# A change to a kernel

A Trainium2 kernel in Tile for eight cores. Each change is traced through the code before it is run; then its result is given, and at the end why.

## The inputs

From the reference program:

~~~python
D_MODEL = 1024
BATCH = 1
SEQ = 256
DEPTH = 2
GRID_W = 64
CTX_LEN = 256
MLA_HEADS = 8
MLA_NOPE = 64
MLA_ROPE = 32
MLA_V = 64
MLA_Q_LORA = 256
MLA_KV_LORA = 128
MLA_SCALE = (MLA_NOPE + MLA_ROPE) ** -0.5
NA_HEADS = 4
NA_HEAD_DIM = 64
NA_WIN_R = 8
NA_WIN_C = 16
NA_COL_BLOCK = 16
NA_KEY_COLS = 32
NA_SCALE = NA_HEAD_DIM ** -0.5
FT_GROUPS = 4
FT_GROUP_DIM = 64
N_EXPERTS = 16
N_GROUPS = 4
EXPERTS_PER_GROUP = N_EXPERTS // N_GROUPS
TOP_K = 2
EXPERT_FF = 256
ROPE_THETA = 10000.0
NORM_EPS = 1e-6
Q_BLOCK = 128
NEG_INF = -1e30
N_BRANCH = 3
MLA_WIDTH = MLA_HEADS * MLA_V
NA_WIDTH = NA_HEADS * NA_HEAD_DIM
FT_WIDTH = FT_GROUPS * FT_GROUP_DIM
IN_SPLITS = (MLA_Q_LORA, MLA_KV_LORA, MLA_ROPE, NA_WIDTH, NA_WIDTH, NA_WIDTH, FT_WIDTH)
IN_WIDTH = sum(IN_SPLITS)
kernel_name = 'hybrid_mla_natten_fnet_groupmoe_block'
_drawn_inputs = setup_float32
def setup_float32(seed: int = 0) -> dict:
    key = jax.random.key(0)
    ks = jax.random.split(key, 32)
    cnt = [0]
    def nrm(shape, scale):
        k = ks[cnt[0]]
        cnt[0] += 1
        return jax.random.normal(k, shape, jnp.float32) * scale
    D = D_MODEL
    L = DEPTH
    return {
        'x': nrm((BATCH, SEQ, D), 1.0),
        'c': nrm((BATCH, D), 1.0),
        'ctx': nrm((BATCH, CTX_LEN, D), 1.0),
        'c_ctx': nrm((D,), 1.0),
        'w_ada': nrm((L, D, 6 * D), 0.5 * D ** -0.5),
        'b_ada': nrm((L, 6 * D), 0.02),
        'norm1_g': 1.0 + nrm((L, D), 0.05),
        'norm2_g': 1.0 + nrm((L, D), 0.05),
        'w_in': nrm((L, D, IN_WIDTH), D ** -0.5),
        'q_norm_g': 1.0 + nrm((L, MLA_Q_LORA), 0.05),
        'w_q_up': nrm((L, MLA_Q_LORA, MLA_HEADS * (MLA_NOPE + MLA_ROPE)), MLA_Q_LORA ** -0.5),
        'kv_norm_g': 1.0 + nrm((L, MLA_KV_LORA), 0.05),
        'w_kv_up': nrm((L, MLA_KV_LORA, MLA_HEADS * (MLA_NOPE + MLA_V)), MLA_KV_LORA ** -0.5),
        'na_rpb': nrm((L, NA_HEADS, 2 * NA_WIN_R - 1, 2 * NA_WIN_C - 1), 0.1),
        'w_gate': nrm((L, D, N_BRANCH * D), D ** -0.5),
        'b_gate': nrm((L, N_BRANCH * D), 0.02),
        'w_br_mla': nrm((L, MLA_WIDTH, D), MLA_WIDTH ** -0.5),
        'w_br_na': nrm((L, NA_WIDTH, D), NA_WIDTH ** -0.5),
        'w_br_ft': nrm((L, FT_WIDTH, D), FT_WIDTH ** -0.5),
        'w_out': nrm((L, D, D), D ** -0.5),
        'router_w': nrm((D, N_EXPERTS), D ** -0.5),
        'router_bias': nrm((N_EXPERTS,), 0.01),
        'w_e_gate': nrm((L, N_EXPERTS, D, EXPERT_FF), D ** -0.5),
        'w_e_up': nrm((L, N_EXPERTS, D, EXPERT_FF), D ** -0.5),
        'w_e_down': nrm((L, N_EXPERTS, EXPERT_FF, D), EXPERT_FF ** -0.5),
        'final_norm_g': 1.0 + nrm((D,), 0.05),
    }
def setup_float32(seed=0):
    import zlib
    import numpy as np
    out = dict(_drawn_inputs(seed))
    spreads = {}
    factors = {'q_norm_g': 6.754, 'kv_norm_g': 8.0, 'na_rpb': 8.0, 'b_gate': 5.925}
    for name, (base, spread) in spreads.items():
        noise = np.random.default_rng([zlib.crc32(name.encode()), seed]).standard_normal(out[name].shape)
        drawn = base * np.exp(spread * noise) if base else spread * noise
        out[name] = jnp.asarray(drawn.astype(out[name].dtype))
    for name, factor in factors.items():
        out[name] = (out[name] * factor).astype(out[name].dtype)
    return out
def setup_inputs():
    return {k: jnp.asarray(v).astype(jnp.bfloat16) for k, v in setup_float32(0).items()}
~~~

## The kernel

This version passes the check below. Parts that the changes do not touch are left out, as marked.

~~~python
import math
import numpy as np
import ml_dtypes
import concourse.bass as bass
from concourse import mybir
BF = mybir.dt.bfloat16
F16 = mybir.dt.float16
F32 = mybir.dt.float32
ALU = mybir.AluOpType
ACT = mybir.ActivationFunctionType
AX = mybir.AxisListType
GROUPS = [list(range(8))]
# ... lines 13 to 19 stand in the diff
        "ctx": (None, ALL, None),
        "w_e_gate": (None, ALL, None, None),
        "w_e_up": (None, ALL, None, None),
        "w_e_down": (None, ALL, None, None),
    }
def _consts():
# ... lines 26 to 68 left out
        for e in range(2):
            sel[r, 2 * r + e, e, :] = 0.5
# ... lines 71 to 79 stand in the diff
    nc = tc.nc
# ... lines 81 to 86 stand in the diff
    pf = np.zeros((128, 400), np.float32)
    pf[:, 0:128] = C["ident"]
    pf[:, 128:256] = C["pair64"]
    pf[:, 256:384] = C["pair32"]
    pf[0:64, 384:400] = C["prio"]
    h["pf"] = nc.inline_tensor(pf, name="c_pf")
# ... lines 93 to 101 stand in the diff
            dbg(nc, name, ap)
    with (
        tc.sbuf_pool(name="cst", bufs=1) as cp,
# ... lines 105 to 111 left out
    ):
        def PS(name="mm"):
            return pb.tile([128, 512], F32, tag="mm", name=name)
        def PSS(name="sm"):
            return psm.tile([128, 512], F32, tag="sm", name=name)
# ... lines 117 to 119 left out
        gcnt = [0]
        def gate_on(ap2):
# ... lines 122 to 127 stand in the diff
        wada = {}
        def load_ada(l, part):
            if l not in wada:
                wada[l] = (wp.tile([128, 8, 768], BF, name=f"wada{l}", tag="we" if l else "wada"), wp.tile([1, 768], BF, name=f"bada{l}", tag="bada"))
            w, b = wada[l]
            wv = ins["w_ada"][l].rearrange("(k p) c -> p k c", p=128)
            if part == 0:
                for kk in range(0, 8, 4):
                    SP.dma_start(out=w[:, kk:kk + 4, 0:256], in_=wv[:, kk:kk + 4, bass.ds(pid * 256, 256)])
                SP.dma_start(out=b[:, 0:256], in_=ins["b_ada"][l:l + 1, bass.ds(pid * 256, 256)])
            else:
                SP.dma_start(out=w[:, :, 256:768], in_=wv[:, :, bass.ds(pid * 512 + 2048, 512)])
                SP.dma_start(out=b[:, 256:768], in_=ins["b_ada"][l:l + 1, bass.ds(pid * 512 + 2048, 512)])
# ... lines 141 to 144 left out
        load_ada(0, 0)
        bT = ap_.tile([128, 2], BF, name="badaT")
        S.dma_start(out=bT[:], in_=ins["b_ada"][0, bass.ds(pid * 256, 256)].rearrange("(k p) -> p k", p=128))
# ... lines 148 to 154 stand in the diff
        ident, prio = kpf[:, 0:128], kpf[0:64, 384:400]
        pair = {64: kpf[:, 128:256], 32: kpf[:, 256:384]}
        half_t = cp.tile([128, 2], F32, name="nhalf")
# ... lines 158 to 166 left out
        S.activation(out=th[:], in_=cc_[:], func=ACT.Tanh, scale=0.5)
        sc2 = ap_.tile([128, 8, 2], F32, name="sc_2")
        V.scalar_tensor_tensor(out=sc2[:], in0=th[:], scalar=1.0, in1=cc_[:], op0=ALU.add, op1=ALU.mult)
        V.tensor_scalar(out=sc2[:], in0=sc2[:], scalar1=0.5, scalar2=None, op0=ALU.mult)
        V.tensor_copy(scs[:, :, 0:2], sc2[:])
        V.tensor_tensor(out=scs[:, :, 32:34], in0=sc2[:], in1=scs[:, :, 0:2], op=ALU.subtract)
        sc4 = ap_.tile([128, 8, 4], BF, name="sc4")
        V.tensor_copy(sc4[:, :, 0:2], sc2[:])
        V.tensor_tensor(out=sc4[:, :, 2:4], in0=sc2[:], in1=sc4[:, :, 0:2], op=ALU.subtract)
# ... lines 176 to 178 left out
        def mod_part(l, c0, n, dst):
            w, b = wada[l]
            ps = PS("modps")
            for k in range(8):
                T.matmul(ps[0:64, :n], scs[:, k, :], w[:, k, c0:c0 + n], start=(k == 0), stop=False)
            T.matmul(ps[0:64, :n], onesb[:], b[:, c0:c0 + n], start=False, stop=True)
# ... lines 185 to 216 stand in the diff
            for q in range(4):
# ... lines 218 to 232 stand in the diff
        def gvec(ap1d, C_, NT, nm):
            W = 1024 // C_
            t = ap_.tile([128, W], BF, name=nm, tag=nm)
            src = bass.AP(ap1d.tensor, ap1d.offset, [[W, C_], [0, NT], [1, W]])
# ... lines 237 to 248 stand in the diff
            SP.dma_start(out=qg[:, 2:3], in_=ins["kv_norm_g"][l, :].rearrange("(t p) -> p t", p=128))
            if mid is not None:
                mid()
            qu = wp.tile([128, 2, 8, 128], BF, name=f"qu{l}", tag="qu")
            for t_ in range(2):
                SP.dma_start(out=qu[:, t_, :, 0:96], in_=ins["w_q_up"][l, t_ * 128:t_ * 128 + 128, :].rearrange("p (h e) -> p h e", h=8))
            W["qu"] = qu
            ku = wp.tile([128, 8, 2, 64], BF, name=f"ku{l}", tag="ku")
# ... lines 257 to 277 stand in the diff
                gv = ins["w_gate"][l].rearrange("(k p) c -> p k c", p=128)
                for b in range(3):
                    SP.dma_start(out=wg[:, :, b, :], in_=gv[:, :, bass.ds(pid * 128 + b * 1024, 128)])
                W["wg"] = wg
                bg = wp.tile([128, 3], BF, name=f"bg{l}", tag="bg")
                SP.dma_start(out=bg[:], in_=ins["b_gate"][l].rearrange("(b x) -> x b", b=3)[bass.ds(pid * 128, 128), :])
                W["bg0"] = bg
                return
            wb = wp.tile([128, 8, 128], BF, name=f"wb{l}", tag="wb")
            SP.dma_start(out=wb[0:64, :, :], in_=ins["w_br_mla"][l, :, bass.ds(pid * 128, 128)].rearrange("(h p) c -> p h c", p=64))
            SP.dma_start(out=wb[64:128, 0:4, :], in_=ins["w_br_na"][l, :, bass.ds(pid * 128, 128)].rearrange("(h p) c -> p h c", p=64))
            SP.dma_start(out=wb[64:128, 4:8, :], in_=ins["w_br_ft"][l, :, bass.ds(pid * 128, 128)].rearrange("(h p) c -> p h c", p=64))
            W["wb"] = wb
        def prep_b(l, W, pin):
# ... lines 292 to 312 stand in the diff
        mrT = ap_.tile([128, 8, 2, 2], F32, name="mrT")
        mpA0 = ap_.tile([128, 2, 2], F32, name="mpT")
        mps = PSS("mpsT")
# ... lines 316 to 320 left out
        V.tensor_tensor(out=mpA0[:], in0=mpv[:, :, 0], in1=bT[:].unsqueeze(2).to_broadcast([128, 2, 2]), op=ALU.add)
        V.tensor_tensor(out=mpA0[:], in0=mpv[:, :, 1], in1=mpA0[:], op=ALU.add)
        with tc.collective(replica_groups=GROUPS, shared_outs=[mrT[:]], sems=1) as cc:
            inc = cc.remote_dma_broadcast_einops(mrT[:], mpA0[:], remote_sem=cc.sems[0], repeat="R p h f -> S p R h f")
            cc.wait_inc(cc.sems[0], inc, acquire=[mrT[:]])
# ... lines 326 to 329 left out
        for l in range(2):
            SP.dma_start(out=zt[l * 15:(l + 1) * 15, 64:95], in_=rpf[l, bass.ds(pid // 2, 1)].rearrange("o d c -> (o d) c"))
        def hold0():
            gate_on(mpA0[0:1, 1, 0:2])
# ... lines 334 to 340 stand in the diff
        for l in range(2):
            t = cp.tile([48, 7, 64], BF, name=f"nab{l}")
            src = bass.AP(rpad[:].tensor, rpad[:].offset + l * 1920 + 4 * 128 + 16, [[1, 48], [128, 7], [1, 64]])
            SP.dma_start(out=t[:], in_=src)
            nabm.append(t)
# ... lines 346 to 354 stand in the diff
        SP.dma_start(out=sel[:], in_=h["sel"][bass.ds(pid, 1)].rearrange("o p e c -> (o p) e c"))
        rw = cp.tile([128, 8, 16], BF, name="k_rw")
# ... lines 357 to 367 stand in the diff
            S.activation(out=sq[:, :width], in_=src_ap, func=ACT.Square, accum_out=ss[:])
            ps = PSS("rs")
            T.matmul(ps[:, 0:1], pair[NT], ss[:], start=True, stop=True)
            ms = rp.tile([128, 1], F32, name="ms")
# ... lines 372 to 380 left out
        def transpose_dk(src, NT, width):
            ps = PS("tp")
# ... lines 383 to 393 left out
        def bcast(shape, dt, src, pattern, nm, alltoall=False):
            dst = ap_.tile(shape, dt, name=nm, tag={"r3": "r16", "ro": "r16"}.get(nm.split("_")[0], nm.split("_")[0]))
            with tc.collective(replica_groups=GROUPS, shared_outs=[dst[:]], sems=1) as cc:
                kw = {"rearrange" if alltoall else "repeat": pattern}
                inc = cc.remote_dma_broadcast_einops(dst[:], src, remote_sem=cc.sems[0], **kw)
                cc.wait_inc(cc.sems[0], inc, acquire=[dst[:]])
            return dst
        Xcur = xb
        for l in range(2):
            full = l == 0
            W = Ws[l]
            TT = 512 if full else 256
            r = rstd_of(Xcur[:], 64, 512, f"a{l}")
            nlc = 2 if full else 1
            if l == 0:
                hh = ap_.tile([128, 512], F32, name="hh")
                V.tensor_scalar(out=hh[:], in0=xb[:], scalar1=r[:], scalar2=None, op0=ALU.mult)
                ps = transpose_dk(hh, 64, 512)
# ... lines 412 to 424 left out
            if dbg is not None:
                hdb = ap_.tile([128, 512], F32, name="hdb", tag="r2")
                S.copy(hdb[:], hTf)
# ... lines 428 to 443 stand in the diff
                for dk in range(8):
                    for src in ((hiv, lov) if use_lo else (h16,)):
                        last = dk == 7 and (src is lov or not use_lo)
                        T.matmul(ps_ap, wcols(dk), src[:, dk, :], start=first, stop=last)
                        first = False
# ... lines 449 to 456 left out
            V.tensor_tensor(out=lg_[:], in0=lv, in1=W["qg"][:].unsqueeze(2).to_broadcast([128, 3, 64]), op=ALU.mult)
            sq = ap_.tile([128, 192], F32, name="lsq")
            S.activation(out=sq[:], in_=lat[:, 0:192], func=ACT.Square)
            lhi = rp.tile([128, 192], BF, name="lhi")
            llo = rp.tile([128, 192], BF, name="llo")
            lgf = lg_[:].rearrange("p a t -> p (a t)")
            S.copy(lhi[:], lgf)
# ... lines 464 to 473 stand in the diff
                T.matmul(po[:, 0:1], sq[:, 0:64], inv_n[:, 0:1], start=True, stop=False)
                T.matmul(po[:, 0:1], sq[:, 64:128], inv_n[:, 0:1], start=False, stop=True)
                T.matmul(po[:, 1:2], sq[:, 128:192], inv_n[:, 1:2], start=True, stop=True)
            ms = rp.tile([128, 2], F32, name="lms")
            V.tensor_scalar(out=ms[:], in0=rps[:, 0:2], scalar1=EPS, scalar2=None, op0=ALU.add)
            rt = rp.tile([128, 2], F32, name="lrt")
            G.tensor_tensor(out=rt[:], in0=ms[:], in1=half_t[:], op=ALU.pow)
# ... lines 481 to 486 stand in the diff
            qps = PS("qps")
            for hd in range(8):
                for t_ in range(2):
# ... lines 490 to 510 left out
            G.tensor_tensor(out=kt[64:128, 0, :], in0=kt[64:128, 0, :], in1=kt[64:128, 1, :], op=ALU.add)
            ktb = rp.tile([128, 2, 64], BF, name="ktb")
            G.tensor_copy(ktb[64:128, 0, :], kt[64:128, 0, :])
# ... lines 514 to 539 stand in the diff
            if not full:
# ... lines 541 to 568 stand in the diff
            if not full:
                G.memset(o1[0:64, 256:384], 0.0)
            def keys(prange, c0, lcs):
                a = r1v[prange, c0 // 32:c0 // 32 + 2]
                return a if lcs == 2 else a[:, 1]
            pcnt = [0]
            def softmax(sp, n):
                nm_ = rp.tile([128, 1], F32, name="nmax")
                V.tensor_reduce(out=nm_[:], in_=sp[:, :n], op=ALU.max, axis=AX.X, negate=True)
                P = rp.tile([128, 512], F16, name="P")
                sm = rp.tile([128, 1], F32, name="psum_")
# ... lines 580 to 586 stand in the diff
            def mla_scores(side, qi):
                ncols = 512 if side == 0 else 256
                sp = PS("sps")
                qs = lambda c0: r1v[:, c0 // 32 + side, 4 * qi:4 * qi + 4, :].rearrange("p r t -> p (r t)")
                kk = lambda c0: keys(slice(0, 128), c0, 2 if side == 0 else 1)
# ... lines 592 to 595 left out
            def na_scores(side):
                ncols = 512 if side == 0 else 256
                sp = PS("sps")
                qn = naq[:, side].rearrange("p r j -> p (r j)")
                if side == 0:
# ... lines 601 to 608 stand in the diff
                tpv = tp[:, 0:256].bitcast(F16)
                for k in range(n // 128):
                    T.transpose(tpv[:, k * 128:k * 128 + 128], Pn[:, k * 128:k * 128 + 128], ident16)
                V.tensor_copy(dst, tpv[:, :n].rearrange("p (k q) -> p k q", q=128))
            def pv(PT, side, p0, nq, ocol):
                op_ = PS("ops")
                nk = 4 if side == 0 else 2
                for k in range(nk):
                    lc, rh = (k // 2, k % 2) if side == 0 else (1, k)
                    T.matmul(op_[p0:p0 + 64, 0:nq], vt[:, lc, rh, p0:p0 + 64], PT[:, k, :], start=(k == 0), stop=(k == nk - 1))
                S.copy(o1[p0:p0 + 64, ocol:ocol + nq], op_[p0:p0 + 64, 0:nq])
            def mla_out(side, Pns):
                ncols = 512 if side == 0 else 256
                PT = ap_.tile([128, 4, 256], F16, name="PT")
                for qi in range(2):
                    p_T(Pns[qi], ncols, PT[:, 0:ncols // 128, qi * 128:qi * 128 + 128])
                pv(PT, side, 0, 256, side * 256)
            def na_out(side, Pn):
                ncols = 512 if side == 0 else 256
                PT = ap_.tile([128, 4, 128], F16, name="PTn")
                p_T(Pn, ncols, PT[:, 0:ncols // 128, :])
                pv(PT, side, 64, 128, side * 128)
# ... lines 631 to 637 stand in the diff
            def ft_b(uc):
                fo = PS("fo")
                i_ = 0
                for t_ in range(2):
                    for cs in range(2):
# ... lines 643 to 676 stand in the diff
                for hd in range(4):
                    T.matmul(mbv[:, half], W["wb"][64:128, hd, :], r2[64:128, 2 * hd + half, 0:nlc * 128], start=(hd == 0), stop=(hd == 3))
# ... lines 679 to 689 left out
            NT = 64 if full else 32
            mdt = BF if full else F16
            ms_ = ap_.tile([128, 8, nhl, NT], mdt, name=f"ms_{l}", tag="ms")
            uv = u[:, 0, :TT].rearrange("p (l r j) -> p r l j", l=nlc, r=8)
            msv = ms_[:].rearrange("p r h (l j) -> p r h l j", l=nlc)
            if full:
# ... lines 696 to 698 left out
                for lc in range(2):
                    V.tensor_tensor(out=msv[:, :, 1, lc], in0=uv[:, :, lc], in1=msv[:, :, 0, lc], op=ALU.subtract)
            else:
# ... lines 702 to 713 stand in the diff
            for k in range(8):
                for hl in range(nhl):
# ... lines 716 to 718 left out
            if full:
                Xp = xb[:]
# ... lines 721 to 727 stand in the diff
            hh2 = normmod(X1[:], modB[l][:, 1, :], modB[l][:, 2, :], NT, WD, r)
            h2hi, h2lo = hilo(transpose_dk(hh2, NT, WD), NT)
            r3 = bcast([128, 8, 8, NT], BF, h2hi, "R p k f -> S p R k f", f"r3_{l}")
            lg = PSS("lg")
            for dk in range(8):
                T.matmul(lg[0:NT, 0:16], h2hi[:, dk, :], rw[:, dk, :], start=(dk == 0), stop=False)
                T.matmul(lg[0:NT, 0:16], h2lo[:, dk, :], rw[:, dk, :], start=False, stop=(dk == 7))
# ... lines 735 to 742 stand in the diff
                for w_, pp in ((0, p1), (1, p2)):
# ... lines 744 to 754 stand in the diff
            S.activation(out=th_, in_=lg[0:NT, 0:16], func=ACT.Tanh, scale=0.5)
# ... lines 756 to 777 left out
            msel = sm_t(16, "msel")
# ... lines 779 to 798 left out
            g16 = ap_.tile([16, NT], F16, name=f"g16_{l}", tag="g16")
# ... lines 800 to 805 stand in the diff
                T.matmul(gp[:, :TT], sel[:, e, :], rg[:].rearrange("p r t -> p (r t)"), start=True, stop=True)
                S.copy(gb[:, e, :], gp[:, :TT])
# ... lines 808 to 820 left out
            nt = TT // 128
            mo = ap_.tile([128, CH, nt, WD], BF, name=f"mo_{l}", tag="r2")
            hv = hid[:].rearrange("p k (t x) -> p k t x", x=128)
# ... lines 824 to 833 stand in the diff
                moh = mo[:, n2 * cpw:n2 * cpw + cpw]
                with tc.collective(replica_groups=GROUPS, shared_outs=[rsh], shared_ins=[moh], sems=1) as cc:
# ... lines 836 to 841 stand in the diff
            D(f"X2_{l}", X2[:])
# ... lines 843 to 846 left out
        V.scalar_tensor_tensor(out=ot[:], in0=Xcur[:], scalar=r[:], in1=fg[:], op0=ALU.mult, op1=ALU.mult)
        ro = bcast([128, 8, 256], BF, ot[:], "R p f -> S p R f", "ro")
        ov = out[0].rearrange("(r j) (c n) -> c j r n", r=8, c=4)
        for cq in range(4):
            SP.dma_start(out=ov[cq], in_=ro[cq * 32:cq * 32 + 32])
~~~

## The check

Each version is built for the chip and then run in the instruction-level simulator with its race detector on. The run must end, and the outputs must be finite and agree with the reference within bounds. A version can fail by a data race, a semaphore race, a deadlock, NaN or inf, wrong values, a read of memory that it has not written, or a refusal by the build. The simulator fills memory that was never written with NaN and refuses most reads of bytes that still belong to an earlier tile. Tile gives a tile its slot at its first write; tiles of one tag take their slots in the order in which the code first writes them, while other ready work may be reordered; a deadlock over slots is found when the kernel is built. The race detector takes semaphore waits and drains, with what follows from them, as order. Queue order serves between TensorE's matmuls and transposes, except in the row-tile case below; on another engine it does not order a compute instruction's write after an earlier compute instruction's read, whatever the distance. It also counts as data races, when nothing orders them, two engines on one PSUM bank and 32-partition quadrant, reads included; two matmuls from different row tiles of one tiling mode into one bank and quadrant; and two Pool instructions in which different Q7 cores both read or both write the same 16 partitions, the cores being counted from each operand's start partition. A wait on an engine's compute instruction covers its earlier compute instructions. Most reads of SBUF or PSUM bytes last written under another tensor's name are refused, padding included.

## Change 1, to the kernel above

~~~diff
--- before.py
+++ after.py
@@ -13,7 +13,7 @@
 ALL = ("core_a", "core_b", "hbm")
 EPS = 1e-6
 MLA_SCALE = 96 ** -0.5
-F = 384
+F = 320
 def input_shard_spec():
     return {
         "x": (None, ALL, None),
@@ -71,9 +71,9 @@
     c["sel"] = sel
     prio = np.tile(np.arange(16, 0, -1, dtype=np.float32)[None], (64, 1))
     c["prio"] = prio
-    ms = np.zeros((2, 64), np.float32)
-    ms[0, 0:32] = 1
-    ms[1, 32:64] = 1
+    ms = np.zeros((34, 64), np.float32)
+    ms[[0, 32], 0:32] = 1
+    ms[[1, 33], 32:64] = 1
     c["msel"] = ms
     return c
 def kernel(tc, ins, outs, dbg=None):
@@ -81,6 +81,8 @@
     out = outs[0]
     V, S, G, T, SP = nc.vector, nc.scalar, nc.gpsimd, nc.tensor, nc.sync
     pid = nc.partition_id()
+    hid_ = pid // 2
+    odd = pid % 2
     C = _consts()
     h = {k: nc.inline_tensor(C[k], name="c_" + k) for k in ("rope", "sel")}
     h["maskb"] = nc.inline_tensor(C["mask"].astype(ml_dtypes.bfloat16), name="c_maskb")
@@ -93,9 +95,9 @@
     ph = np.zeros((128, 1376), np.uint16)
     ph[:, 0:128] = C["ident"].astype(np.float16).view(np.uint16)
     ph[:, 128:1152] = C["dft_n"].reshape(128, 1024).view(np.uint16)
-    ph[0:64, 1152:1280] = C["dft_d"].view(np.uint16)
+    ph[64:128, 1152:1280] = C["dft_d"].view(np.uint16)
     ph[0:48, 1280:1312] = C["skew"].astype(ml_dtypes.bfloat16).view(np.uint16)
-    ph[0:2, 1312:1376] = C["msel"].astype(ml_dtypes.bfloat16).view(np.uint16)
+    ph[0:34, 1312:1376] = C["msel"].astype(ml_dtypes.bfloat16).view(np.uint16)
     h["ph"] = nc.inline_tensor(ph.view(np.float16), name="c_ph")
     def D(name, ap):
         if dbg is not None:
@@ -122,6 +124,9 @@
             n = gcnt[0]
             gcnt[0] += 1
             SP.dma_start(out=gscr[:].bitcast(ap2.dtype)[n:n + 1, 0:2], in_=ap2)
+        warm = cp.tile([1, 2], F32, name="warm")
+        V.memset(warm[:], 0.0)
+        S.activation(out=warm[:], in_=warm[:], func=ACT.Tanh)
         cc_ = ap_.tile([128, 8, 2], BF, name="cvec")
         SP.dma_start(out=cc_[:, :, 0], in_=ins["c"][0, :].rearrange("(k p) -> p k", p=128))
         SP.dma_start(out=cc_[:, :, 1], in_=ins["c_ctx"][:].rearrange("(k p) -> p k", p=128))
@@ -148,7 +153,7 @@
         xb = ap_.tile([128, 512], BF, name="xb")
         for ch in range(2):
             for lc, nm in enumerate(("x", "ctx")):
-                S.dma_start(out=xb[ch * 64 + lc * 32: ch * 64 + lc * 32 + 32, :], in_=ins[nm][0, :, ch * 512: ch * 512 + 512])
+                G.dma_start(out=xb[ch * 64 + lc * 32: ch * 64 + lc * 32 + 32, :], in_=ins[nm][0, :, ch * 512: ch * 512 + 512])
         g1T = ap_.tile([128, 8], BF, name="g1T")
         S.dma_start(out=g1T[:], in_=ins["norm1_g"][0, :].rearrange("(k p) -> p k", p=128))
         kpf = cload("pf", [128, 400], F32, S)
@@ -185,32 +190,27 @@
             tmp = ap_.tile([2, 512], F32, name="modtmp")
             S.copy(tmp[:, :n], ps[32:34, :n])
             V.tensor_tensor(out=tmp[:, :n], in0=ps[0:2, :n], in1=tmp[:, :n], op=ALU.add)
-            S.copy(dst[:, 0, :], tmp[:, :n])
-            V.tensor_tensor(out=dst[:, 1, :], in0=tmp[:, :n], in1=dst[:, 0, :], op=ALU.subtract)
-        def mod_send(l, parts, m=None):
-            if m is None:
-                m = ap_.tile([2, 2, 768], BF, name=f"modp{l}", tag="modp")
+            S.copy(dst[0:2], tmp[:, :n])
+            V.tensor_tensor(out=dst[32:34], in0=tmp[:, :n], in1=dst[0:2], op=ALU.subtract)
+        def mod_send(l, parts):
+            n = sum(512 if p_ else 256 for p_ in parts)
+            m = ap_.tile([34, n], BF, name=f"modp{l}")
+            G.memset(m[:], 0.0)
+            o_ = 0
             for p_ in parts:
-                o_ = 256 if p_ else 0
                 w_ = 512 if p_ else 256
-                mod_part(l, o_, w_, m[:, :, o_:o_ + w_])
+                mod_part(l, 256 if p_ else 0, w_, m[:, o_:o_ + w_])
+                o_ += w_
             return m
-        def mod_share(m, dst):
-            with tc.collective(replica_groups=GROUPS, shared_outs=[dst[:]], sems=1) as cc:
-                inc = cc.remote_dma_broadcast_einops(dst[:], m, remote_sem=cc.sems[0], repeat="R p h f -> S p R h f")
-                cc.wait_inc(cc.sems[0], inc, acquire=[dst[:]])
         def mod_bcast_a(d, i_, gv, outt):
             ps = PS("mba")
             for ch in range(2):
                 r0 = 4 * i_ + 2 * ch
-                for hl in range(2):
-                    T.matmul(ps[ch * 64:ch * 64 + 64, :], msl[:], d[:, r0:r0 + 2, hl, :], start=(hl == 0), stop=(hl == 1))
-            if outt is not None:
-                if i_ == 0:
-                    S.copy(outt, ps[:])
-                else:
-                    V.scalar_tensor_tensor(out=outt, in0=ps[:], scalar=1.0, in1=gv, op0=ALU.add, op1=ALU.mult)
-            return ps
+                T.matmul(ps[ch * 64:ch * 64 + 64, :], msl[:], d[:, r0:r0 + 2, :], start=True, stop=True)
+            if i_ == 0:
+                S.copy(outt, ps[:])
+            else:
+                V.scalar_tensor_tensor(out=outt, in0=ps[:], scalar=1.0, in1=gv, op0=ALU.add, op1=ALU.mult)
         def mod_load_b(l, d, g2v):
             n = 512 if l == 0 else 256
             m = ap_.tile([128, 4, n], F32, name=f"modb{l}")
@@ -218,15 +218,15 @@
                 ps = PS("mbb")
                 if l == 0:
                     for ch in range(2):
-                        for hl in range(2):
-                            T.matmul(ps[ch * 64:ch * 64 + 64, :], msl[:], d[:, 2 * q + ch, hl, :], start=(hl == 0), stop=(hl == 1))
+                        T.matmul(ps[ch * 64:ch * 64 + 64, :], msl[:], d[:, 2 * q + ch, :], start=True, stop=True)
                 else:
                     for cq in range(4):
-                        for hl in range(2):
-                            T.matmul(ps[cq * 32:cq * 32 + 32, 0:256], msl[:, 0:32], d[:, 2 * q + cq // 2, hl, (cq % 2) * 256:(cq % 2) * 256 + 256],
-                                     start=(hl == 0), stop=(hl == 1), tile_position=(0, cq * 32))
+                        T.matmul(ps[cq * 32:cq * 32 + 32, 0:256], msl[:, 0:32], d[:, 2 * q + cq // 2, (cq % 2) * 256:(cq % 2) * 256 + 256],
+                                 start=True, stop=True, tile_position=(0, cq * 32))
                 if q == 2:
                     V.scalar_tensor_tensor(out=m[:, q, :], in0=ps[:, :n], scalar=1.0, in1=g2v, op0=ALU.add, op1=ALU.mult)
+                elif q == 0:
+                    S.activation(out=m[:, q, :], in_=ps[:, :n], func=ACT.Copy, scale=0.5)
                 else:
                     S.copy(m[:, q, :], ps[:, :n])
             return m
@@ -237,12 +237,12 @@
             SP.dma_start(out=t[:], in_=src)
             return t
         def load_a(l, W, hold=None, mid=None):
-            w = wp.tile([128, 8, 1440], BF, name=f"win{l}", tag="win")
+            w = wp.tile([128, 8, 416], BF, name=f"win{l}", tag="win")
             wv = ins["w_in"][l].rearrange("(k p) c -> p k c", p=128)
-            for kk in range(0, 8, 2):
-                if kk == 4 and hold is not None:
-                    hold()
-                SP.dma_start(out=w[:, kk:kk + 2, :], in_=wv[:, kk:kk + 2, :])
+            for kk in range(0, 8, 4):
+                SP.dma_start(out=w[:, kk:kk + 4, :], in_=wv[:, kk:kk + 4, 0:416])
+            if hold is not None:
+                hold()
             W["in"] = w
             qg = wp.tile([128, 3], BF, name=f"qg{l}", tag="qg")
             SP.dma_start(out=qg[:, 0:2], in_=ins["q_norm_g"][l, :].rearrange("(t p) -> p t", p=128))
@@ -257,21 +257,29 @@
             SP.dma_start(out=ku[:].rearrange("p h i e -> p (h i e)"), in_=ins["w_kv_up"][l])
             W["ku"] = ku
             W["qg0"] = qg
+        def load_na(l, W):
+            w = wp.tile([128, 8, 4, 64], BF, name=f"wna{l}", tag="wna")
+            wv = ins["w_in"][l].rearrange("(k p) c -> p k c", p=128)
+            for i_, c0 in enumerate((672, 928, 416, 1184)):
+                SP.dma_start(out=w[:, :, i_, :], in_=wv[:, :, bass.ds(hid_ * 64 + c0, 64)])
+            W["na"] = w
         def prep_a(l, W, pin):
             w, qu, qg = W["in"], W["qu"], W["qg0"]
             kr = wp.tile([128, 8, 128], BF, name=f"kr{l}", tag="kr")
             krd = kr[:].rearrange("p k (a d e) -> p k a d e", a=2, d=2)
             for d_ in range(2):
-                pin(G.tensor_copy(krd[:, :, 0, d_, :], w[:, :, 384:416]))
-                pin(G.tensor_copy(krd[:, :, 1, d_, 0:16], w[:, :, 400:416]))
-                pin(G.tensor_copy(krd[:, :, 1, d_, 16:32], w[:, :, 384:400]))
+                pin(V.tensor_copy(krd[:, :, 0, d_, :], w[:, :, 384:416]))
+                pin(V.tensor_copy(krd[:, :, 1, d_, 0:16], w[:, :, 400:416]))
+                pin(V.tensor_copy(krd[:, :, 1, d_, 16:32], w[:, :, 384:400]))
             W["kr"] = kr
             qgf = wp.tile([128, 3], F32, name=f"qgf{l}", tag="qgf")
-            pin(G.tensor_scalar(out=qgf[:, 0:2], in0=qg[:, 0:2], scalar1=MLA_SCALE, scalar2=None, op0=ALU.mult))
-            pin(G.tensor_copy(qgf[:, 2:3], qg[:, 2:3]))
+            pin(V.tensor_scalar(out=qgf[:, 0:2], in0=qg[:, 0:2], scalar1=MLA_SCALE, scalar2=None, op0=ALU.mult))
+            pin(V.tensor_copy(qgf[:, 2:3], qg[:, 2:3]))
             W["qg"] = qgf
-            pin(G.tensor_copy(qu[:, :, :, 96:112], qu[:, :, :, 80:96]))
-            pin(G.tensor_copy(qu[:, :, :, 112:128], qu[:, :, :, 64:80]))
+        def prep_q(W, pin):
+            qu = W["qu"]
+            pin(V.tensor_copy(qu[:, :, :, 96:112], qu[:, :, :, 80:96]))
+            pin(V.tensor_copy(qu[:, :, :, 112:128], qu[:, :, :, 64:80]))
         def load_b(l, W, part):
             if part == 0:
                 wg = wp.tile([128, 8, 3, 128], BF, name=f"wg{l}", tag="wg")
@@ -292,21 +300,24 @@
             bgf = wp.tile([128, 3], F32, name=f"bgf{l}", tag="bgf")
             pin(G.tensor_scalar(out=bgf[:], in0=W["bg0"][:], scalar1=0.5, scalar2=None, op0=ALU.mult))
             W["bg"] = bgf
-        def load_c(l, W):
-            wo = wp.tile([128, 8, 1024], BF, name=f"wo{l}", tag="wo")
+        def load_c(l, W, part):
             ov = ins["w_out"][l].rearrange("(k p) c -> p k c", p=128)
+            if part != 1:
+                W["wo"] = wp.tile([128, 8, 1024], BF, name=f"wo{l}", tag="wo")
             for kk in range(0, 8, 4):
-                SP.dma_start(out=wo[:, kk:kk + 4, :], in_=ov[:, kk:kk + 4, :])
-            W["wo"] = wo
-        def load_d(l, W):
-            we = wp.tile([128, 2, 2, 8, 256], BF, name=f"we{l}", tag="we")
-            wd = wp.tile([128, 2, 2, 1024], BF, name=f"wd{l}", tag="wd")
-            for e in range(2):
-                SP.dma_start(out=we[:, e, 0], in_=ins["w_e_gate"][l, e].rearrange("(k p) f -> p k f", p=128))
-                SP.dma_start(out=we[:, e, 1], in_=ins["w_e_up"][l, e].rearrange("(k p) f -> p k f", p=128))
-            for e in range(2):
-                SP.dma_start(out=wd[:, e], in_=ins["w_e_down"][l, e].rearrange("(k p) f -> p k f", p=128))
-            W["we"], W["wd"] = we, wd
+                if part in (kk // 4, 2):
+                    SP.dma_start(out=W["wo"][:, kk:kk + 4, :], in_=ov[:, kk:kk + 4, :])
+        def load_d(l, W, part):
+            if part == 2:
+                W["wd"] = wp.tile([128, 2, 2, 1024], BF, name=f"wd{l}", tag="wd")
+                for e in range(2):
+                    SP.dma_start(out=W["wd"][:, e], in_=ins["w_e_down"][l, e].rearrange("(k p) f -> p k f", p=128))
+                return
+            if part == 0:
+                W["we"] = wp.tile([128, 2, 2, 8, 256], BF, name=f"we{l}", tag="we")
+            e = part
+            SP.dma_start(out=W["we"][:, e, 0], in_=ins["w_e_gate"][l, e].rearrange("(k p) f -> p k f", p=128))
+            SP.dma_start(out=W["we"][:, e, 1], in_=ins["w_e_up"][l, e].rearrange("(k p) f -> p k f", p=128))
         Ws = [{}, {}]
         modA = [None, None]
         modB = [None, None]
@@ -334,7 +345,7 @@
             SP.dma_start(out=rpad[:].rearrange("l d c -> (l d) c"), in_=zt[:, bass.ds(16 - (pid % 2) * 16, 128)])
         load_a(0, Ws[0], hold=hold0)
         ident_pin = lambda i_: i_
-        prep_a(0, Ws[0], ident_pin)
+        load_na(0, Ws[0])
         maskb = cp.tile([48, 64], BF, name="k_mask")
         SP.dma_start(out=maskb[:], in_=h["maskb"][bass.ds(pid % 2, 1)].rearrange("o p c -> (o p) c"))
         nabm = []
@@ -346,9 +357,8 @@
         rope = cp.tile([128, 3, 64], F32, name="k_rope")
         SP.dma_start(out=rope[:], in_=h["rope"][bass.ds(pid, 1)].rearrange("o p a t -> (o p) a t"))
         load_b(0, Ws[0], 0)
-        prep_b(0, Ws[0], ident_pin)
         kph = cload("ph", [128, 1376], F16)
-        ident16, dftd = kph[:, 0:128], kph[0:64, 1152:1280]
+        ident16, dftd = kph[:, 0:128], kph[64:128, 1152:1280]
         dftn = kph[:, 128:1152].rearrange("p (a b c) -> p a b c", a=2, b=2)
         skew = kph[0:48, 1280:1312].bitcast(BF)
         sel = cp.tile([16, 2, 128], F16, name="k_sel")
@@ -357,11 +367,13 @@
         SP.dma_start(out=rw[:], in_=ins["router_w"][:, :].rearrange("(k p) e -> p k e", p=128))
         rbias = cp.tile([64, 16], BF, name="k_rb")
         SP.dma_start(out=rbias[:], in_=bass.AP(ins["router_bias"][:].tensor, 0, [[0, 64], [1, 16]]))
-        msl_t = cp.tile([2, 64], BF, name="k_msl")
-        SP.dma_start(out=msl_t[:].bitcast(F16), in_=h["ph"][0:2, 1312:1376])
+        msl_t = cp.tile([34, 64], BF, name="k_msl")
+        SP.dma_start(out=msl_t[:].bitcast(F16), in_=h["ph"][0:34, 1312:1376])
         msl = msl_t
         g1v1 = gvec(ins["norm1_g"][1, :], 2, 64, "n1g1")
         g2vs = [gvec(ins["norm2_g"][l, :], 2 if l == 0 else 4, 64 if l == 0 else 32, f"n2g{l}") for l in range(2)]
+        load_ada(0, 1)
+        load_b(0, Ws[0], 1)
         def rstd_of(src_ap, NT, width, nm):
             sq = ap_.tile([128, 512], BF, name="sqj")
             ss = rp.tile([128, 1], F32, name="ss")
@@ -428,16 +440,14 @@
                 D(f"h1_{l}", hdb[:])
             h16 = ap_.tile([128, 8, 64], F16, name=f"h16_{l}", tag="h16")
             S.copy(h16[:], hTf.rearrange("p (k t) -> p k t", k=8))
-            r16 = ap_.tile([128, 8, 8, nlc * 32], F16, name=f"r16_{l}", tag="r16")
-            r1 = ap_.tile([128, 12, 8, 32], BF, name=f"r1_{l}", tag="r1")
+            r16 = ap_.tile([128, 8, 8, 64], F16, name=f"r16_{l}", tag="r16")
+            r1 = ap_.tile([128, F // 32, 8, 32], BF, name=f"r1_{l}", tag="r1")
             nsend = 2
             cst_ = tc.collective(replica_groups=GROUPS, shared_outs=[r16[:], r1[:]], sems=2)
             cc = cst_.__enter__()
-            inc = cc.remote_dma_broadcast_einops(r16[:], h16[:, :, 0:nlc * 32], remote_sem=cc.sems[0], repeat="R p k t -> S p R k t")
+            inc = cc.remote_dma_broadcast_einops(r16[:], h16[:], remote_sem=cc.sems[0], repeat="R p k t -> S p R k t")
             cc.wait_inc(cc.sems[0], inc, acquire=[r16[:]])
-            if l == 1:
-                prep_a(1, W, tc.keep_in_program_order)
-                prep_b(1, W, tc.keep_in_program_order)
+            prep_a(l, W, tc.keep_in_program_order)
             win = W["in"]
             def proj_T(ps_ap, wcols, use_lo):
                 first = True
@@ -464,10 +474,7 @@
             V.tensor_tensor(out=llo[:], in0=lgf, in1=lhi[:], op=ALU.subtract)
             src1 = ap_.tile([128, 8, F], BF, name=f"src1_{l}", tag="src1")
             src16 = src1[:].bitcast(F16)
-            kps = PS("kps")
-            for hd in range(8):
-                T.matmul(kps[0:64, hd * 64:hd * 64 + 64], W["ku"][:, hd, 0, :], lhi[:, 128:192], start=True, stop=False)
-                T.matmul(kps[0:64, hd * 64:hd * 64 + 64], W["ku"][:, hd, 0, :], llo[:, 128:192], start=False, stop=True)
+            G.memset(src1[0:64, :, 256:320], 0.0)
             rps = PSS("rps")
             for hf in range(2):
                 po = rps[hf * 64:hf * 64 + 64, :]
@@ -481,6 +488,11 @@
             dg = rp.tile([64, 2, 64], F32, name="ldg")
             V.tensor_tensor(out=dg[:], in0=ident[0:64, 0:64].unsqueeze(1).to_broadcast([64, 2, 64]),
                             in1=rt[0:64, :].unsqueeze(2).to_broadcast([64, 2, 64]), op=ALU.mult)
+            prep_q(W, tc.keep_in_program_order)
+            kps = PS("kps")
+            for hd in range(8):
+                T.matmul(kps[0:64, hd * 64:hd * 64 + 64], W["ku"][:, hd, 0, :], lhi[:, 128:192], start=True, stop=False)
+                T.matmul(kps[0:64, hd * 64:hd * 64 + 64], W["ku"][:, hd, 0, :], llo[:, 128:192], start=False, stop=True)
             vps = PS("vps")
             T.matmul(vps[64:128, :], lhi[:, 128:192], W["ku"][:, :, 1, :], start=True, stop=False)
             T.matmul(vps[64:128, :], llo[:, 128:192], W["ku"][:, :, 1, :], start=False, stop=True)
@@ -514,26 +526,10 @@
             G.tensor_tensor(out=ktb[64:128, 1, :], in0=kt[64:128, 0, :], in1=ktb[64:128, 0, :], op=ALU.subtract)
             G.tensor_copy(src1[64:128, :, 128:256], ktb[64:128].rearrange("p a t -> p (a t)").unsqueeze(1).to_broadcast([64, 8, 128]))
             S.activation(out=src16[64:128, :, 256:320], in_=vps[64:128, :].rearrange("p (a t) -> p a t", a=8), func=ACT.Copy, scale=rt[64:128, 1:2])
-            nps, fps_ = PS("nps"), PS("ftp")
-            for hd in range(4):
-                proj_T(nps[0:64, hd * 64:hd * 64 + 64], lambda dk: win[:, dk, 416 + hd * 64:480 + hd * 64], False)
-                proj_T(nps[0:64, 256 + hd * 64:320 + hd * 64], lambda dk: win[:, dk, 672 + hd * 64:736 + hd * 64], False)
-                proj_T(fps_[0:64, hd * 64:hd * 64 + 64], lambda dk: win[:, dk, 1184 + hd * 64:1248 + hd * 64], False)
-            nvp = PSS("nvp")
-            for dk in range(8):
-                T.matmul(nvp[64:128, 0:256], h16[:, dk, :], win[:, dk, 928:1184], start=(dk == 0), stop=(dk == 7))
-            nq4 = nps[0:64, 0:256].rearrange("p (h l e j) -> p h l e j", h=4, l=2, e=2)
-            sq4 = src16[0:64, :, 320:352].rearrange("p (h e) (l j) -> p h e l j", h=4, l=2)
-            for lc in range(2):
-                S.activation(out=sq4[:, :, :, lc, :], in_=nq4[:, :, lc], func=ACT.Copy, scale=0.125)
-            V.tensor_copy(src16[0:64, :, 256:320].rearrange("p (h e) t -> p h e t", h=4),
-                          nps[0:64, 256:512].rearrange("p (h t) -> p h t", h=4).unsqueeze(2).to_broadcast([64, 4, 2, 64]))
-            S.copy(src16[0:64, :, 352:384], fps_[0:64, 0:256].rearrange("p (s j) -> p s j", s=8))
-            S.copy(src16[64:128, :, 320:384].rearrange("p (a e) f -> p a e f", e=2),
-                   nvp[64:128, 0:256].rearrange("p (a o f) -> p a o f", a=4, o=1).to_broadcast([64, 4, 2, 64]))
             inc = cc.remote_dma_broadcast_einops(r1[:], src1[:].rearrange("p s (x t) -> p s x t", t=32), remote_sem=cc.sems[1], rearrange="R p S x t -> S p x R t")
             cc.wait_inc(cc.sems[1], inc, acquire=[r1[:]])
             cst_.__exit__(None, None, None)
+            prep_b(l, W, tc.keep_in_program_order)
             if l == 0:
                 for t in nabm:
                     tc.keep_in_program_order(V.tensor_tensor(out=t[:], in0=t[:], in1=maskb[:].unsqueeze(1).to_broadcast([48, 7, 64]), op=ALU.add))
@@ -541,28 +537,40 @@
                 xq = ap_.tile([128, 256], F32, name="xq")
                 for cq in range(4):
                     tc.keep_in_program_order(G.tensor_copy(xq[cq * 32:cq * 32 + 32, :], Xcur[(cq // 2) * 64:(cq // 2) * 64 + 32, (cq % 2) * 256:(cq % 2) * 256 + 256]))
+            gate_on(r1[0:1, 0, 0, 0:2])
+            if l == 0:
+                load_ada(1, 0)
+                load_ada(1, 1)
+                load_c(0, W, 0)
+            else:
+                load_d(1, W, 1)
             gt = ap_.tile([128, 3, TT], F32, name=f"gt_{l}", tag="gt")
-            for b3 in range(3):
+            def gates(b3):
                 gps = PS("gps")
                 for dk in range(8):
-                    T.matmul(gps[:, :TT], W["wg"][:, dk, b3, :], r16[:, :, dk, :].rearrange("p r (l j) -> p l r j", l=nlc), start=(dk == 0), stop=(dk == 7))
+                    T.matmul(gps[:, :TT], W["wg"][:, dk, b3, :], r16[:, :, dk, 0:nlc * 32].rearrange("p r (l j) -> p l r j", l=nlc), start=(dk == 0), stop=(dk == 7))
                 S.activation(out=gt[:, b3, :], in_=gps[:, :TT], func=ACT.Tanh, scale=0.5, bias=W["bg"][:, b3:b3 + 1])
-            gate_on(r1[0:1, 0, 0, 0:2])
-            if l == 0:
-                load_ada(0, 1)
-                load_b(0, W, 1)
-                load_ada(1, 0)
-                load_ada(1, 1)
+            r16m = lambda dk: r16[:, :, dk, :].rearrange("p r (l j) -> p l r j", l=2)
+            kvp, qup = PS("kvp"), PS("qup")
+            for i_, pp in ((0, kvp), (2, qup)):
+                for dk in range(8):
+                    T.matmul(pp[:], W["na"][:, dk, i_:i_ + 2, :].rearrange("p a c -> p (a c)"), r16m(dk), start=(dk == 0), stop=(dk == 7))
+            kv16 = ap_.tile([128, 512], F16, name="kv16")
+            S.copy(kv16[:], kvp[:])
+            naq = ap_.tile([64, 2, 8, 16], F16, name="naq")
+            S.activation(out=naq[:].rearrange("p l r j -> p (l r) j"), in_=qup[0:64, :].rearrange("p (x j) -> p x j", j=32)[:, :, bass.ds(odd * 16, 16)], func=ACT.Copy, scale=0.125)
+            u16 = ap_.tile([128, 256], F16, name="u16")
+            if full:
+                V.tensor_copy(u16[64:128, :], qup[64:128, bass.ds(odd * 256, 256)])
             else:
-                load_c(1, W)
+                V.tensor_copy(u16[64:128, :], qup[64:128, 0:256])
             vt = ap_.tile([128, 2, 2, 128], F16, name=f"vt_{l}", tag="vt")
+            vtp = PSS("vtp")
+            vtv = vtp[:, 0:128].bitcast(F16)
+            for k in range(4):
+                T.transpose(vtv[:, k * 64:k * 64 + 64], kv16[64:128, k * 128:k * 128 + 128], kph[64:128, 64:128])
+            V.tensor_copy(vt[:].rearrange("p a b c -> p (a b) c")[:, :, 64:128], vtv[:, 0:256].rearrange("p (a c) -> p a c", a=4))
             r1f = r1[:].bitcast(F16)
-            naq = rp.tile([64, 2, 8, 16], F16, name="naq")
-            G.tensor_copy(naq[:], r1f[0:64, 10].rearrange("p r (l j) -> p l r j", l=2))
-            for rr in range(4):
-                for lc in range(2):
-                    G.tensor_copy(vt[32 * rr:32 * rr + 32, lc].rearrange("p h (x f) -> p h x f", x=4),
-                                  r1f[64 + 32 * lc:96 + 32 * lc, 8:12].rearrange("p x (h r) f -> p r h x f", r=4)[:, rr])
             r1v = r1[:]
             o1w = 512 if full else 384
             o1 = ap_.tile([128, o1w], F16, name=f"o1_{l}", tag="o1")
@@ -580,7 +588,7 @@
                 S.activation(out=P[:, :n], in_=sp[:, :n], func=ACT.Exp, bias=nm_[:], accum_out=sm[:])
                 ri = rp.tile([128, 1], F32, name="rinv")
                 V.reciprocal(out=ri[:], in_=sm[:])
-                Pn = ap_.tile([128, 512], F16, name="Pn%d" % (pcnt[0] % 3))
+                Pn = ap_.tile([128, 512], F16, name="Pn%d" % (pcnt[0] % 4))
                 pcnt[0] += 1
                 V.tensor_scalar(out=Pn[:, :n], in0=P[:, :n], scalar1=ri[:], scalar2=None, op0=ALU.mult)
                 return Pn
@@ -601,8 +609,8 @@
                     for r4 in range(4):
                         T.matmul(sp[32 * r4:32 * r4 + 32, 0:256], skew, nabm[l][:, 3 - r4:7 - r4, :].rearrange("p a b -> p (a b)"),
                                  start=True, stop=False, tile_position=(0, 32 * r4), skip_group_check=True)
-                    T.matmul(sp[:, 0:256], qn, r1f[0:64, 8], start=False, stop=True, skip_group_check=True)
-                T.matmul(sp[:, ncols - 256:ncols], qn, r1f[0:64, 9], start=True, stop=True)
+                    T.matmul(sp[:, 0:256], qn, kv16[0:64, 0:256], start=False, stop=True, skip_group_check=True)
+                T.matmul(sp[:, ncols - 256:ncols], qn, kv16[0:64, 256:512], start=True, stop=True)
                 return softmax(sp, ncols)
             def p_T(Pn, n, dst):
                 tp = PSS("ptp")
@@ -631,7 +639,7 @@
             def ft_a():
                 fps = PS("fps")
                 for t_ in range(2):
-                    T.matmul(fps[:, t_ * 128:t_ * 128 + 128], r1f[0:64, 11, 4 * t_:4 * t_ + 4, :].rearrange("p r t -> p (r t)"), dftd, start=True, stop=True)
+                    T.matmul(fps[:, t_ * 128:t_ * 128 + 128], u16[64:128, t_ * 128:t_ * 128 + 128], dftd, start=True, stop=True)
                 uc = ap_.tile([128, 256], F16, name="uc")
                 S.copy(uc[:], fps[:, 0:256])
                 return uc
@@ -643,34 +651,43 @@
                         T.matmul(fo[64:128, 0:256], uc[:, t_ * 128 + cs * 64:t_ * 128 + cs * 64 + 64], dftn[:, t_, cs, :], start=(i_ == 0), stop=(i_ == 3))
                         i_ += 1
                 S.copy(o1[64:128, nlc * 128:nlc * 128 + 256], fo[64:128, 0:256])
+            pn0 = na_scores(0)
+            if full:
+                pn1 = na_scores(1)
+            uc = ft_a()
+            gates(0)
+            gates(1)
+            na_out(0, pn0)
+            ft_b(uc)
+            if full:
+                na_out(1, pn1)
+            gates(2)
             p00 = mla_scores(0, 0)
             p01 = mla_scores(0, 1)
+            for rr in range(4):
+                for lc in range(2):
+                    G.tensor_copy(vt[32 * rr:32 * rr + 32, lc, :, 0:64].rearrange("p h (x f) -> p h x f", x=2),
+                                  r1f[64 + 32 * lc:96 + 32 * lc, 8:10].rearrange("p x (h r) f -> p r h x f", r=4)[:, rr])
             if full:
-                uc = ft_a()
                 p10 = mla_scores(1, 0)
                 p11 = mla_scores(1, 1)
-                mla_out(0, (p00, p01))
-                pn0 = na_scores(0)
-                ft_b(uc)
+                mpB0 = mod_send(0, [1])
+            mla_out(0, (p00, p01))
+            if full:
                 mla_out(1, (p10, p11))
-                pn1 = na_scores(1)
-                na_out(0, pn0)
-                na_out(1, pn1)
-            else:
-                pn0 = na_scores(0)
-                uc = ft_a()
-                mla_out(0, (p00, p01))
-                ft_b(uc)
-                na_out(0, pn0)
             D(f"o1_{l}", o1[:])
             r2 = bcast([128, 8, o1w], F16, o1[:], "R p f -> S p R f", f"r2_{l}")
-            gate_on(r2[0:1, 0, 0:2])
             if l == 0:
-                load_c(0, W)
-                mrB0 = wp.tile([2, 8, 2, 512], BF, name="mrB0", tag="win")
-                mod_share(mod_send(0, [1])[:, :, 256:768], mrB0)
-            else:
-                load_d(1, W)
+                mp1 = mod_send(1, [0, 1])
+                mrB0 = wp.tile([34, 8, 512], BF, name="mrB0", tag="win")
+                mr1 = wp.tile([34, 8, 768], BF, name="mr1", tag="mr1")
+                with tc.collective(replica_groups=GROUPS, shared_outs=[mrB0[:], mr1[:]], sems=2) as cc:
+                    for i_, (d_, m_) in enumerate(((mrB0, mpB0), (mr1, mp1))):
+                        inc = cc.remote_dma_broadcast_einops(d_[:], m_[:], remote_sem=cc.sems[i_], repeat="R p f -> S p R f")
+                        cc.wait_inc(cc.sems[i_], inc, acquire=[d_[:]])
+                gate_on(mr1[0:1, 0, 0:2])
+                load_c(0, W, 1)
+                load_d(0, W, 2)
             ma, mb, mc = PS("ma"), PS("mb"), PS("mc")
             mbv = mb[:, :TT].rearrange("p (l r e j) -> p e l r j", l=nlc, r=8, e=2)
             for half in range(2):
@@ -702,12 +719,10 @@
                 V.tensor_tensor(out=msv[:, :, 0, 0], in0=uv[:, :, 0], in1=u[:, 1, :TT].rearrange("p (r j) -> p r j", r=8), op=ALU.add)
             rm = bcast([128, 8, nhl * NT], mdt, ms_[:].rearrange("p r h t -> p r (h t)"), "R p S f -> S p R f", f"rm_{l}", alltoall=True)
             if l == 0:
+                modB[0] = mod_load_b(0, mrB0, g2vs[0][:])
                 gate_on(rm[0:1, 0, 0:2])
-                mp1 = mod_send(1, [0, 1])
-                load_d(0, W)
-                modB[0] = mod_load_b(0, mrB0, g2vs[0][:])
-                mr1 = wp.tile([2, 8, 2, 768], BF, name="mr1", tag="win")
-                mod_share(mp1[:], mr1)
+                load_d(0, W, 0)
+                load_d(0, W, 1)
             CH = 2 if full else 4
             WD = 1024 // CH
             yp = PS("yp")
@@ -721,7 +736,7 @@
             else:
                 Xp = xq[:]
             X1 = ap_.tile([128, WD], F32, name=f"X1_{l}", tag="X1")
-            V.scalar_tensor_tensor(out=X1[:], in0=yp[:, :WD], scalar=0.5, in1=modB[l][:, 0, :], op0=ALU.mult, op1=ALU.mult)
+            V.tensor_tensor(out=X1[:], in0=yp[:, :WD], in1=modB[l][:, 0, :], op=ALU.mult)
             V.tensor_tensor(out=X1[:], in0=X1[:], in1=Xp, op=ALU.add)
             D(f"X1_{l}", X1[:])
             r = rstd_of(X1[:], NT, WD, f"b{l}")
@@ -735,8 +750,8 @@
             if l == 0:
                 modA[1] = ap_.tile([128, 2, 512], F32, name="modA1")
                 for i_ in range(2):
-                    mod_bcast_a(mr1[:, :, :, 0:256], i_, g1v1[:], modA[1][:, i_, :])
-                modB[1] = mod_load_b(1, mr1[:, :, :, 256:768], g2vs[1][:])
+                    mod_bcast_a(mr1[:, :, 0:256], i_, g1v1[:], modA[1][:, i_, :])
+                modB[1] = mod_load_b(1, mr1[:, :, 256:768], g2vs[1][:])
             hg_ps = {}
             def gate_up(e, f):
                 p1, p2 = PS("hg"), PS("hu")
@@ -744,11 +759,6 @@
                     for dk in range(8):
                         T.matmul(pp[:, :TT], W["we"][:, e, w_, dk, f * 128:f * 128 + 128], r3[:, :, dk, :], start=(dk == 0), stop=(dk == 7))
                 hg_ps[e, f] = p1, p2
-            if l == 0:
-                gate_on(r3[0:1, 0, 0, 0:2])
-                load_a(1, Ws[1])
-                load_b(1, Ws[1], 0)
-                load_b(1, Ws[1], 1)
             def sm_t(w_, nm):
                 return ap_.tile([64, w_], F32, name="g_" + nm)[0:NT]
             th_ = sm_t(16, "th")
@@ -800,6 +810,13 @@
             S.copy(g16[:], gtp[0:16, 0:NT])
             rg = bcast([16, 8, NT], F16, g16[:], "R p f -> S p R f", f"rg_{l}")
             gate_up(0, 1)
+            if l == 0:
+                gate_on(rg[0:1, 0, 0:2])
+                load_a(1, Ws[1])
+                load_na(1, Ws[1])
+                load_b(1, Ws[1], 0)
+                load_b(1, Ws[1], 1)
+                load_c(1, Ws[1], 2)
             gb = ap_.tile([128, 2, TT], F32, name=f"gb_{l}", tag="gt")
             for e in range(2):
                 gp = PS("gp")
@@ -824,10 +841,13 @@
             rs = ap_.tile([128, WD], BF, name=f"rs_{l}", tag="rs")
             cpw = CH // 2
             for n2 in range(2):
+                dpl = [PS("dps") for t_ in range(nt)]
+                for ks in ((0, 1, 2), (3,)):
+                    for t_ in range(nt):
+                        for k in ks:
+                            T.matmul(dpl[t_][:], hv[:, k, t_], W["wd"][:, k // 2, k % 2, n2 * 512:n2 * 512 + 512], start=(k == 0), stop=(k == 3))
                 for t_ in range(nt):
-                    dps = PS("dps")
-                    for k in range(4):
-                        T.matmul(dps[:], hv[:, k, t_], W["wd"][:, k // 2, k % 2, n2 * 512:n2 * 512 + 512], start=(k == 0), stop=(k == 3))
+                    dps = dpl[t_]
                     eng = S.copy if t_ % 2 else V.tensor_copy
                     eng(mo[:, n2 * cpw:n2 * cpw + cpw, t_, :], dps[:].rearrange("p (c n) -> p c n", c=cpw))
                 rsh = rs[n2 * 64:n2 * 64 + 64]
@@ -836,6 +856,10 @@
                     inc = cc.remote_dma_broadcast_einops(rsh, moh.rearrange("p c t n -> p (c t) n"), remote_sem=cc.sems[0],
                                                          reduce="R (S j) a n -> S (a j) n", op=ALU.add)
                     cc.wait_inc(cc.sems[0], inc, acquire=[rsh], acquire_for_writing=[moh])
+            if l == 0:
+                gate_on(rs[64:65, 0:2])
+                load_d(1, Ws[1], 2)
+                load_d(1, Ws[1], 0)
             X2 = ap_.tile([128, WD], F32, name=f"X2_{l}", tag="X2")
             V.tensor_tensor(out=X2[:], in0=rs[:], in1=modB[l][:, 3, :], op=ALU.mult)
             V.tensor_tensor(out=X2[:], in0=X2[:], in1=X1[:], op=ALU.add)
~~~

### Trace

1. The hunks, in order.
 - `F` 384→320; `msel` becomes [34,64] with rows 0, 32 and 1, 33; `hid_`, `odd` are new; `dft_d` moves to partitions 64:128.
 - `warm` tile; `xb` loaded from the Pool queue.
 - `mod_part`/`mod_send`: a [34,n] tile holds hi rows 0:2 and lo rows 32:34; `mod_share` goes. `mod_bcast_a`, `mod_load_b`: one K=34 matmul each; a 0.5 scale for q==0.
 - `load_a`: 416 columns; new `load_na` (tag `wna`); `prep_a` moves to VectorE, `prep_q` split off; `load_c`, `load_d` in parts.
 - `load_ada(0, 1)` and `load_b(0, Ws[0], 1)` move early.
 - `r16` always 64 tokens; `r1` has 10 blocks; `kps` moves later; the neighbourhood and Fourier projections leave the send.
 - New `kvp`, `qup`, `kv16`, `u16`, `vtp`; `naq` moves from `rp` to `ap_` and is filled from `qup`; gates become a function; attention reordered; `Pn` modulo 4.
 - One collective for `mrB0` and `mr1`; X1 loses its 0.5; layer-1 weight loads move; four `dps` banks interleaved; a gate on `rs`.

2. Hi/lo packing. Does any row of the 34 reach a matmul unwritten? `G.memset(m[:], 0.0)` covers all rows, then `S.copy(dst[0:2], ...)` and `V.tensor_tensor(out=dst[32:34], ...)` fill four. The broadcast `"R p f -> S p R f"` fills all 34 rows of `mrB0` and `mr1`. `ms[[0, 32], 0:32] = 1` adds hi and lo of vector 0 into columns 0:32, rows 1 and 33 into 32:64; the rest are 0×0. `msl_t` is loaded from `h["ph"][0:34, 1312:1376]`, exactly the stored block. Both inputs of the subtraction start at partition 0, so the Trainium skill's two-quadrant hang on VectorE does not apply.

3. Widths. `mod_send(1,[0,1])` gives n=768: part 0 in 0:256, part 1 in 256:768; readers use `mr1[:, :, 0:256]` and `mr1[:, :, 256:768]`. `mod_send(0,[1])` gives 512, equal to `mrB0`. `d[:, r0:r0+2, :]` is 2×256=512 moving columns. Is K=34 with `tile_position=(0, cq*32)` a new kind of operand? The kept `skew` matmul has K=48 with `tile_position=(0, 32 * r4)`, so the 64-row by 32-column position is in use already; row tile 0 throughout, each output on its own quadrant.

4. The 0.5. `m[:, 0]` is scaled 0.5 while copied, for both layers, and X1 is `yp * modB[l][:, 0]`. Same product; one PSUM input only. Closed.

5. Projection columns. Splits give q 416, k 672, v 928, ft 1184. `load_na` takes `hid_*64 + c0` for (672, 928, 416, 1184), so `kvp` holds k on 0:64, v on 64:128; `qup` holds q on 0:64, ft on 64:128. The last start is 3*64+1184=1376, end 1440, in range. Columns run (l r j), 2×8×32. The old send gave destination S=(h e) the j half e of head h: the new `bass.ds(odd * 16, 16)` over j=32 does that. The old FT split 256 columns (hd, 64 tokens) into s=8 of 32, so destination s had head s//2 and side s%2: `qup[64:128, bass.ds(odd * 256, 256)]` matches in layer 0. In layer 1 the odd cores now compute side 0 instead of 1. Does a reader want side 1 there? The FT matmuls stand in left-out lines; layer 1 keeps only the x side (`nlc` is 1), so even cores carry what it needs and odd cores now carry the same valid side.

6. Neighbourhood values. `T.transpose(vtv[:, k*64:...], kv16[64:128, k*128:...], kph[64:128, 64:128])`: input [64,128], identity block on the diagonal at the same partitions, output [128,64] F16. k=0 is side 0 rows 0–3, k=3 is side 1 rows 4–7, which is `vt[:, lc, rh]` with lc=k//2, rh=k%2. The Trainium skill says 2-byte transposes write in aligned pairs; runs of 64 at even starts satisfy it. 256 F16 fill 128 F32 columns of one bank.

7. `vt` halves. `pv(PT, side, 64, ...)` reads columns 64:128, written by the `vtv` copy before `na_out`. The Pool copies fill 0:64 from `r1f[..., 8:10]`, traced before `mla_out`. `src16[64:128, :, 256:320]` is the latent value block, x=8, 9. Partitions 0:64 of blocks 8, 9 are sent too; `G.memset(src1[0:64, :, 256:320], 0.0)` writes them. Do the Pool copies meet different Q7 cores on one partition group? Each is 32 partitions starting at its operand's start, so among these copies core 0 meets only even groups of 16 partitions and core 1 only odd ones, for every start multiple of 32.

8. Fourier and scores. `u16[64:128]` and `dftd = kph[64:128, ...]` share partitions 64:128 and the constant is stored there. `kv16[0:64, 0:256]` replaces block 8, `256:512` block 9, in the same (r j) order. `naq` is fully written. `qup` is read by ScalarE on quadrants 0, 1 and by VectorE on 2, 3, different quadrants of one bank. `o1` in layer 1: 0:256 mla, 256:384 memset; lower rows 0:128 na, 128:384 ft. No hole.

9. `Pn` slots. Layer 0: pn0→0, pn1→1, p00→2, p01→3, p10→0, p11→1. Both `na_out` calls stand before p10, so slots 0 and 1 have their last reads traced earlier even with one buffer.

10. Tag order on weights. `we`: wada1, we0, we1. wada1's last read is `mod_send(1, [0, 1])`, before `load_d(0, W, 0)`; we0's reads precede the `rs` gate, then `load_d(1, Ws[1], 0)`. `win`: win0, mrB0, win1; mrB0's reads in `mod_load_b(0, ...)` precede `load_a(1, ...)`. `wo1` follows the `yp` reads. `bada`: b1 is first written in `load_ada(1, 0)` before b0's read in `mod_send(0, [1])`. With one buffer the SP queue would stall; does that read need a later SP load? It needs `wada[0]`, loaded by the now-early `load_ada(0, 1)`, and PSUM; scores and gates before it use `wg`, `na`, `nabm`, loaded earlier. No cycle.

11. Readiness. `prep_a` and `prep_q` stand before the users of `kr`, `qgf` and `qu`; `prep_b` before `gates`. Layer-1 `we` needs part 0 (end of layer 0) and part 1 (after the r1 gate), both traced before `gate_up`; `wd` part 2 likewise. `gate_on` calls: hold0, r1 twice, mr1, rm, rg, rs = 7; before: hold0, r1 twice, r2 twice, rm, r3 = 7, so `gscr` rows suffice.

12. PSUM slots. `dpl` holds four `mm` tiles at once in layer 0 (nt=4), filled for k 0–2, then 3. The pool's count is left out. `gate_up` holds two per call; if (0,0) is also pending at (0,1), as the order suggests, four are already live beside `gp`. `hid` consumes all gate/up banks before the last k, and the copies free the four for n2=1. Open only in the unseen count.

13. SBUF. Old `win` slot: 24,576 bytes for mr1. New: win 8,192 (mrB0) + mr1 12,288 + wna 4,096 = 24,576. Added: kv16 1,024, u16 512, naq 512, Pn3 1,024, total 3,072. Freed: r1 1,024, modp 3,072−2,560=512, naq in `rp` 512 per buffer, total at least 2,048. `warm` adds one small slot. The growth is small; the limit cannot be formed from the printed lines.

14. Engine legality. The `xb` DMA from Pool has no cast. Register offsets on ScalarE and VectorE PSUM reads stay element aligned (multiples of 16 and 256 F32) and inside the bank: 256+256=512. Outputs go to SBUF, so the narrow-PSUM-write rule is not met. `prep_a` copies are SBUF to SBUF.

15. No fault was found. The riskiest new access is the register-offset read of `qup`, closed by the (l r j) layout of `r16m` against the old (h e) split; next are the four live `dps` banks and the tight SBUF balance. The forecast is a pass, with the doubt on those unseen pool counts.

Verdict before the run: it passes the check (chance of passing: 75 in 100).

### Result

The version passed the check.

## Why change 1 passed

A near version read memory that it had not written, or went out of bounds:

~~~text
concourse.bass_interp.WorkerFailure: Worker process crashed during simulation: 1 (exit code 1), 2 (exit code 1), 3 (exit code 1), 4 (exit code 1), 5 (exit code 1), 6 (exit code 1), 7 (exit code 1), 8 (exit code 1)
Worker 1 raised RuntimeError: Attempt to read data for sbuf tensor src1_0_386 (id: 63) accessed memory that's partially uninitialized
(The other workers' errors are in this exception's `raised`, and on stderr.)
~~~

From that version to this one:

~~~diff
--- before.py
+++ after.py
@@ -475,4 +475,5 @@
             src1 = ap_.tile([128, 8, F], BF, name=f"src1_{l}", tag="src1")
             src16 = src1[:].bitcast(F16)
+            G.memset(src1[0:64, :, 256:320], 0.0)
             rps = PSS("rps")
             for hf in range(2):
~~~

The easiest place to break was the send of `src1`. Before the change the 384-column block was filled on both partition halves: partitions 0:64 of columns 256:384 got neighbourhood k, q and the Fourier part. The change removes those writes and sets `F = 320`, but the latent values still go only to `src16[64:128, :, 256:320]`. The send takes all of it, `src1[:].rearrange("p s (x t) -> p s x t", t=32)`, so 64 partitions × 8 destinations × 64 columns would be read with no writer.

`G.memset(src1[0:64, :, 256:320], 0.0)` covers exactly that block. The near version differs by this line alone, and its message names `src1_0_386` as "partially uninitialized"; the only printed read of the tile is this send, which under `rearrange=` is a push, so each core reads the whole of its own `src1`. The deciding rule is the check's: a push like this send may not read memory never written. No printed consumer uses those bytes: the neighbourhood scores now read `kv16`, and the `vt` copies read `r1f[64 + 32 * lc:96 + 32 * lc, 8:10]`, partitions 64 and up.

Elsewhere, the packed vectors are held by `G.memset(m[:], 0.0)`, which fills rows 2:32 of the [34, n] tile before the K=34 matmul; without it those rows would be sent unwritten (not run).

On a chip. No chip run of this version is shown, and a pass in the simulator leaves that open.

The trace in hindsight. The forecast was right. Step 7 decided it, naming the `src1` memset as the writer of "Partitions 0:64 of blocks 8, 9"; the near run confirms that need. Step 15 ranked the riskiest access elsewhere, on `qup`.
In step 5 the column order (l r j), 2×8×32, is what `r16m` gives; the old `"p (h l e j)"` shows `e=2` cutting the 32 tokens of a side into halves of 16, so `bass.ds(odd * 16, 16)` takes the same half.
Steps 5, 12 and 13 leaned on left-out Fourier lines, the PSUM pool count and the SBUF limit; the passing build settles that four `dps` tiles and the space fit. Step 10 assumed one buffer; the build found no slot deadlock.

To carry over. When a change drops producers that filled part of a staging tile but still sends the whole tile, check that every partition and column of the send keeps a writer, even where no receiver uses the bytes.
